# A change to a kernel

A Trainium2 kernel in raw Bass. Each change is traced through the code before it is run; then its result is given, and at the end why.

## The inputs

From the reference program:

~~~python
D_MODEL = 1024
BATCH = 1
SEQ = 512
DEPTH = 2
HG_HEADS = 4
HG_DIM = 128
HG_WIDTH = HG_HEADS * HG_DIM
HG_CHUNK = 64
NSA_HEADS = 8
NSA_KV_HEADS = 2
NSA_GROUP = NSA_HEADS // NSA_KV_HEADS
NSA_DIM = 64
NSA_WIDTH = NSA_HEADS * NSA_DIM
NSA_KV_WIDTH = NSA_KV_HEADS * NSA_DIM
CMP_LEN = 32
CMP_STRIDE = 16
CMP_HIDDEN = 256
SLC_LEN = 64
SLC_TOP = 16
SLC_QBLOCK = 32
WINDOW = 512
SWA_QBLOCK = 128
N_BRANCH = 3
MIX_WIDTH = HG_WIDTH + NSA_WIDTH
D_FF = ((8 * D_MODEL + 3 * 256 - 1) // (3 * 256)) * 256
ROPE_THETA = 10000.0
RMS_EPS = 1e-6
NEG = -1e30
FORCED_SCORE = 1e9
IN_SPLITS = (HG_WIDTH, HG_WIDTH, HG_WIDTH, HG_WIDTH, NSA_WIDTH,
             NSA_KV_WIDTH, NSA_KV_WIDTH, NSA_KV_WIDTH, NSA_KV_WIDTH, NSA_KV_WIDTH, NSA_KV_WIDTH,
             NSA_HEADS * N_BRANCH)
IN_WIDTH = sum(IN_SPLITS)
IN_SPLIT_POINTS = tuple(int(v) for v in np.cumsum(IN_SPLITS)[:-1])
DEPTH_2 = 1
HEAD_DIM = 64
FOX_HEADS = 8
FOX_WIDTH = FOX_HEADS * HEAD_DIM
DIFF_HEADS = 4
def setup_inputs(seed=0):
    out = dict(first_inputs(seed))
    for name, value in second_inputs(seed + 1).items():
        if name != "x":
            out[name + "_2"] = value
    return out
def setup_inputs(seed=0):
    import zlib
    import numpy as np
    out = dict(_drawn_inputs(seed))
    spreads = {}
    factors = {'hg_lb_logits': 5.621,
     'q_gain': 4.261,
     'k_gain': 4.115,
     'cmp_pe_k': 3.168,
     'g_mix_2': 3.455,
     'b_fgate_2': 4.58,
     'lambda_q2_2': 3.255,
     'lambda_k2_2': 8.0,
     'g_diff_sub_2': 7.875,
     'g_cross_2': 8.0,
     'g_mem_2': 8.0,
     'g_ffn_2': 2.915,
     'b_group_2': 8.0,
     'b_expert_2': 8.0,
     'g_final_2': 2.757}
    for name, (base, spread) in spreads.items():
        noise = np.random.default_rng([zlib.crc32(name.encode()), seed]).standard_normal(out[name].shape)
        drawn = base * np.exp(spread * noise) if base else spread * noise
        out[name] = __import__('jax').numpy.asarray(drawn.astype(out[name].dtype))
    for name, factor in factors.items():
        out[name] = (out[name] * factor).astype(out[name].dtype)
    return out
~~~

## The kernel

This version passes the check below. Parts that the changes do not touch are left out, as marked.

~~~python
from contextlib import ExitStack
import numpy as np
import concourse.bass as bass
from concourse import mybir
F32 = mybir.dt.float32
F32R = mybir.dt.float32r
BF16 = mybir.dt.bfloat16
I32 = mybir.dt.int32
ALU = mybir.AluOpType
ACT = mybir.ActivationFunctionType
AX = mybir.AxisListType
P = 128
T = 512
D = 1024
KO = D // P
QT = T // P
DEPTH = 2
HEADS = 8
CMP_N = (T - 32) // 16 + 1
FF = 2816
FFC = FF // P
RING = 4
MEM = 256
# ... lines 24 to 32 left out
T_CMP = 26
T_WO = 34
T_FFI = 42
T_FFO = 86
T_LAYER = 108
B_FQ, B_FK, B_FV, B_DQ, B_DK, B_DV, B_CK, B_CV = 0, 4, 8, 12, 16, 20, 24, 26
B_GA, B_AB, B_WO, B_CQ, B_CO, B_TILES = 28, 44, 52, 60, 62, 64
NTILES = DEPTH * T_LAYER + B_TILES
C_MIX, C_FFN, C_GN, C_QG, C_KG, C_PE, C_LB, NCOL = 0, 8, 16, 17, 18, 21, 85, 93
ARENA = 20480
LEVELS = 7
MISC = 8 * 24 + 2 * 2 * 64
# ... lines 45 to 52 left out
TWO_PI = 2 * np.pi
ROPES = 7
# ... lines 55 to 61 stand in the diff
    evac=20,
    f=4, ln=4, kd=4, kqexp=4, ediff=4, eexp=4, e=4, gram=16, at=16, qk=4,
# ... lines 64 to 66 left out
    qh=4, ql=4, kh=2, kl=2, dbuild=2, hid=2, kc=1, kce=1, vc=1, vcc=1,
    ket=3, kec=3, osum=4, oc=4, ds=3, s=3,
# ... lines 69 to 75 stand in the diff
def build(nc, ring_w, xT_in, cols_in, misc_in, tabs_in, masks_in, par_in, sel_in, pos_in, memT_in, gfin_in,
          w_gate, w_up, w_down, hm_dram, y_dram, out):
    ctx = ExitStack()
    with ctx:
        def sb(name, shape, dt=F32):
            return ctx.enter_context(nc.sbuf_tensor(name, shape, dt))
        PS = ctx.enter_context(nc.psum_tensor("PS", [P, 8, 512], F32))
        xT = sb("xT", [P, KO, T])
        def aliased(dt, *shapes):
            with ExitStack() as scope:
                return [scope.enter_context(nc.sbuf_tensor(name, shape, dt)) for name, shape in shapes]
        xh, xl = aliased(F32R, ("xh", [P, KO, T]), ("xl", [P, KO, T]))
        xraw = sb("xraw", [P, 2 * KO * T])
        xn = xraw[:, 0:KO * T].rearrange("p (a b) -> p a b", b=T)
        xr = xraw[:, KO * T:].rearrange("p (a b) -> p a b", b=T)
        wlo, = aliased(F32R, ("wlo", [P, RING, 1024]))
        ring = sb("ring", [P, RING, 1024])
        whi = sb("whi", [P, 2, 1024], F32R)
        wsm = sb("wsm", [P, 2, 7 * 24 + P], F32R)
        cols = sb("cols", [P, DEPTH, NCOL])
        lcol = sb("lcol", [P, NCOL])
        misc_all = sb("misc_all", [P, DEPTH, MISC])
        misc = sb("misc", [P, MISC])
# ... lines 99 to 102 left out
        eps = sb("eps", [P, 4])
        grp = eps[:, 2:4]
        sq2 = sb("sq2", [P, 2, T])
        lnb = sb("lnb", [P, T])
        cos, sin = tabs[:, 0:T], tabs[:, T:2 * T]
        ones_d, ones_h, ones_64, rotm, ident = (mats[:, i * P:i * P + P] for i in range(5))
# ... lines 109 to 111 left out
        arena_r, = aliased(F32R, ("arena_r", [P, ARENA]))
        arena = sb("arena", [P, ARENA])
        def at_(off, *shape):
            n = int(np.prod(shape))
            assert off + n <= ARENA, (off, n)
            v = arena[:, off:off + n]
            if len(shape) == 2:
                v = v.rearrange("p (a b) -> p a b", b=shape[1])
            elif len(shape) == 3:
                v = v.rearrange("p (a b c) -> p a b c", b=shape[1], c=shape[2])
            elif len(shape) == 4:
                v = v.rearrange("p (a b c d) -> p a b c d", b=shape[1], c=shape[2], d=shape[3])
            return v
# ... lines 125 to 132 left out
        kr = at_(17920, 2, T)
        Vn = at_(18944, 4, 256)
        VC = at_(19968, 2, 4, 64)
        E = at_(0, LEVELS, T)
        craw = at_(18944, 2, T)
        keT = at_(7680, 3, 4, P)
# ... lines 139 to 148 stand in the diff
        sga = at_(12288, 16, T)
        memn = at_(12288, KO, MEM)
        merged = sga[:, 0:8, :]
        LOADED = dict(G=8192, U=12288, D=16384)
        HIGH = dict(G=arena_r[:, 0:4096], U=arena_r[:, 4096:8192], D=xl[:, :, :].rearrange("p a b -> p (a b)"))
# ... lines 154 to 179 left out
        xs, = aliased(F32R, ("xs", [P, 2, 2, T]))
# ... lines 181 to 183 left out
        rstd = rrs[:, 0, :]
# ... lines 185 to 187 left out
        DB = ekb[:, :, :].rearrange("p (v a) (g s) -> p v a g s", a=2, g=2)
# ... lines 189 to 199 left out
        sems = {k: ctx.enter_context(nc.semaphore(k)) for k in EV}
# ... lines 201 to 205 left out
        a_ch = ctx.enter_context(nc.semaphore("a_ch"))
        v_ch = ctx.enter_context(nc.semaphore("v_ch"))
# ... lines 208 to 249 left out
        def lin(i, u, mult=1, c=0):
# ... lines 251 to 265 left out
        def nth(name, l, n):
            return l * EV[name] + (n + CREDIT.get(name, 0))
        def nsa_items():
            items = []
            for qt in range(QT):
# ... lines 271 to 279 left out
                for br in range(2):
                    for h in range(HEADS):
# ... lines 282 to 288 left out
                        full[br].append(dict(kind="full", n=n, sc=sc, nb=qt + 1, pv=pv,
                                             L=Lt[:, qt % 2, 8 + 8 * br + h:9 + 8 * br + h]))
# ... lines 291 to 300 left out
        def causal_item(kind, qt, q, kk, pv, L, extra=()):
# ... lines 302 to 373 left out
        LAG_T, LAG_V = 3, 4
# ... lines 375 to 394 left out
        def _(sp):
# ... lines 396 to 412 left out
            sp.wait_ge(sems["xs"], nth("xs", DEPTH, 8))
# ... lines 414 to 456 left out
                sp.dma_start(out[qt], yg[2 * qt]).then_inc(s_out, 16)
# ... lines 458 to 471 stand in the diff
                pool.wait_ge(sems["split"], base + t)
                pool.sem_inc(sems["whi"], 1)
                pool.sem_inc(sems["split"], 1)
# ... lines 475 to 487 left out
            with pool.Fori(0, DEPTH) as l:
                base = l * T_LAYER
                for t in range(T_FFI):
# ... lines 491 to 510 stand in the diff
                nc.gpsimd.tensor_copy(idxi[0:TB, u % 2:u % 2 + 1], tabx[:, i * 2 + u, :]).then_inc(MS["gx"], 1)
# ... lines 512 to 544 left out
        def _(act_e):
            def ln_exp_tables():
                if tables["set"] != "ln exp":
# ... lines 548 to 564 stand in the diff
                    for c in range(KO):
                        act_e.wait_ge(sems["xr"], nth("xr", l, 8 * m + c + 1))
                        nc.scalar.activation(xh[:, c, :], xr[:, c, :], ACT.Identity).then_inc(sems["xh"], 1)
            def late_norm(l):
                ln_exp_tables()
                for c in range(KO):
                    act_e.wait_ge(sems["h"], nth("h", l, c + 1))
# ... lines 572 to 578 stand in the diff
            ch = {"base": 0, "n": 0}
            def a_step():
                ch["n"] += 1
                return ch["base"] + ch["n"]
            def head_squares(l, h):
                if h >= 2:
# ... lines 585 to 590 stand in the diff
                nc.scalar.activation(qg[:, r % 2, 0:n], src, ACT.Identity, scale=gain)
                return nc.scalar.activation(sq2[:, r % 2, 0:n], src, ACT.Square)
            def evac(l, t):
# ... lines 594 to 605 left out
                else:
                    ins = nc.scalar.activation(craw[:, t - 18, :], src, ACT.Identity)
# ... lines 608 to 618 stand in the diff
                    ln_exp_tables()
                    act_e.wait_ge(sems["f"], nth("f", l, i + 1))
                    nc.scalar.activation(ftmp[:, i % 2, :], ftmp[:, i % 2, :], ACT.Ln).then_inc(sems["ln"], 1)
# ... lines 622 to 649 left out
                        act_e.wait_ge(sems["hn"], nth("hn", l, 4))
# ... lines 651 to 710 left out
                        act_e.wait_ge(sems["hn"], nth("hn", l, i - 1))
# ... lines 712 to 714 left out
                elif kind == "wh":
                    for k in range(4):
                        act_e.wait_ge(sems["hn"], nth("hn", l, k + 1))
# ... lines 718 to 720 left out
                elif kind == "ffn":
                    def body(j):
                        for u in range(2):
                            act_e.wait_ge(sems["scaled"], l * (2 * FFC) + j * 4 + (2 * u + 1))
                            act_e.wait_ge(sems["act"], l * FFC + j * 2 + (u + 1))
                            nc.scalar.activation(sq2[:, u, :], ftmp[:, u, :], ACT.Silu).then_inc(sems["silu"], 1)
                    tables["set"] = None
                    with act_e.Fori(0, FFC // 2) as j:
                        body(j)
# ... lines 730 to 736 stand in the diff
                    nc.scalar.activation(tabs[:, :], tabs[:, :], ACT.Sin).then_inc(sems["act_once"], 1)
                elif kind == "lam":
                    act_e.wait_ge(sems["dve_once"], ONCE["lam"])
                    nc.scalar.activation(small[:, 0:2], small[:, 0:2], ACT.Exp).then_inc(sems["act_once"], 1)
                elif kind == "feat":
# ... lines 742 to 767 left out
                elif kind == "tok":
                    t0, nt, dst, sem = TOK2[i]
                    act_e.wait_ge(sems["tile"], nth("tile", l, t0 + nt))
                    buf = {"fv": fv, "dv": dv, "cv": cvt}[sem]
# ... lines 772 to 923 left out
            for qt in range(QT):
# ... lines 925 to 928 left out
                nc.scalar.activation(small[:, 4 + qt:5 + qt], small[:, qt:qt + 1], ACT.Ln, scale=1.0 / D,
                                           bias=eps[:, 0:1]).then_inc(a_ch, 1)
# ... lines 931 to 934 left out
        def _(v):
            ch = {"base": 0, "n": 0}
            def v_step():
                ch["n"] += 1
                return ch["base"] + ch["n"]
            def low_parts(l, m):
                for c in range(KO):
                    v.wait_ge(sems["xh"], nth("xh", l, 8 * m + c + 1))
                    nc.vector.tensor_tensor(xl[:, c, :], xr[:, c, :], xh[:, c, :], ALU.subtract
                                            ).then_inc(sems["xn"], 1)
            def stream(l, k, tile, value, buf=None):
                buf = k % 2 if buf is None else buf
                v.wait_ge(sems["tile"], tile)
                nc.vector.tensor_copy(xs[:, buf, 0, :], value).then_inc(v_ch, 1)
                v.wait_ge(v_ch, v_step())
                nc.vector.tensor_tensor(xs[:, buf, 1, :], value, xs[:, buf, 0, :], ALU.subtract
                                        ).then_inc(sems["xs"], 1)
            def step(l, kind, i):
                if kind == "norm" and i == 1:
                    v.wait_ge(sems["sq"], nth("sq", l, 16))
                    for c in range(1, KO):
                        ins = nc.vector.tensor_tensor(sq8[:, 0, :], sq8[:, 0, :], sq8[:, c, :], ALU.add)
                        if c < KO - 1:
                            ins.then_inc(v_ch, 1)
# ... lines 959 to 964 stand in the diff
                        nc.vector.scalar_tensor_tensor(out=xr[:, c, :], in0=xT[:, c, :], scalar=lcol[:, g:g + 1],
# ... lines 966 to 971 stand in the diff
                                                  lcol[:, C_LB + i:C_LB + i + 1], ALU.mult, ALU.add).then_inc(v_ch, 1)
# ... lines 973 to 1027 left out
                elif kind == "rr":
                    n = T if i < 6 else CMP_N
                    cs, sn = (cos, sin) if i < 6 else (cos[:, 31::16], sin[:, 31::16])
                    dst = qr[:, i, :] if i < 4 else kr[:, i - 4, :] if i < 6 else kcr[:, 0:CMP_N]
# ... lines 1032 to 1098 left out
                                            ).then_inc(sems["hn"], 1)
# ... lines 1100 to 1111 left out
                elif kind == "ffn":
                    with v.Fori(0, FFC // 2) as j:
                        v.wait_ge(sems["rstd"], nth("rstd", l, 2))
                        for u in range(2):
                            v.wait_ge(sems["tile"], l * T_LAYER + j * 4 + (T_FFI + 2 * u + 1 + RING))
                            nc.vector.tensor_tensor(ftmp[:, u, :], PS[:, 2 * u, :], rstd, ALU.mult
                                                    ).then_inc(sems["scaled"], 1)
                            v.wait_ge(sems["tile"], l * T_LAYER + j * 4 + (T_FFI + 2 * u + 2 + RING))
                            nc.vector.tensor_tensor(gtmp[:, T * u:T * u + T], PS[:, 2 * u + 1, :], rstd, ALU.mult
                                                    ).then_inc(sems["scaled"], 1)
                            v.wait_ge(sems["scaled"], l * (2 * FFC) + j * 4 + (2 * u + 2))
                            v.wait_ge(sems["silu"], l * FFC + j * 2 + (u + 1))
                            nc.vector.tensor_tensor(act[:, j * 2 + u, :], sq2[:, u, :], gtmp[:, T * u:T * u + T],
                                                    ALU.mult).then_inc(sems["act"], 1)
                    with v.Fori(0, FFC // 2) as j:
                        v.wait_ge(sems["act"], nth("act", l, FFC))
                        for u in range(2):
                            v.wait_ge(sems["tile"], l * T_LAYER + j * 2 + (T_FFO + u - 1 + RING))
                            nc.vector.tensor_copy(xs[:, u, 0, :], act[:, j * 2 + u, :]).then_inc(sems["xsh"], 1)
# ... lines 1131 to 1137 stand in the diff
                    n = NORMS2[i][0]
                    v.wait_ge(sems["rstd"], nth("rstd", l, n + 1))
                    for c in range(KO):
                        g = (M_MIX, M_MEM, M_CROSS, M_FFN)[i] + c
                        buf, src, w = (xr, xT, T) if i in (0, 2) else (memn, memn, MEM) if i == 1 else (xn, xT, T)
                        nc.vector.scalar_tensor_tensor(out=buf[:, c, :], in0=src[:, c, :], scalar=par[:, g:g + 1],
                                                       in1=rstd[:, 0:w], op0=ALU.mult, op1=ALU.mult
                                                       ).then_inc(sems["xr" if i in (0, 2) else "xn"], 1)
# ... lines 1146 to 1207 left out
                elif kind == "rr":
# ... lines 1209 to 1211 left out
                    dst = dq[:, i, :] if i < 4 else dk[:, i - 4, :]
# ... lines 1213 to 1233 left out
                elif kind == "kouter":
                    if i == 0:
                        for k in range(8):
                            stream(l, k, nth("tile", l, B_WO + k - 1), merged[:, k, :])
                    else:
# ... lines 1239 to 1245 stand in the diff
                nc.vector.reciprocal(Rc[:, 0:16], Lt[:, qt % 2, 0:16]).then_inc(v_ch, 1)
                v.wait_ge(v_ch, v_step())
# ... lines 1248 to 1271 left out
            def cross_combine(l, qt):
# ... lines 1273 to 1276 left out
                                              ).then_inc(v_ch, 1)
# ... lines 1278 to 1284 stand in the diff
                                                   in1=xh[:, c, :], op0=ALU.mult, op1=ALU.subtract
                                                   ).then_inc(sems["xn"], 1)
                for c in range(KO):
                    if c < 7:
                        v.wait_ge(sems["res"], nth("res", l, 7 * n + c + 1))
                    else:
                        v.wait_ge(sems["tile"], nth("tile", l, last_tile))
# ... lines 1292 to 1297 stand in the diff
            def nsa_combine(l, last):
                qt, part = last
                b, bank = ((1, 5), (0, 7), (2, 6))[part]
                h = slice(8 * b, 8 * b + 8)
# ... lines 1302 to 1326 left out
            def attend(l, items, combine):
                for s in range(len(items) + LAG_V):
# ... lines 1329 to 1356 left out
                    if it:
# ... lines 1358 to 1362 left out
                        if it["kind"] == "mix":
                            src = PS[:, 3 + t % 2, 0:n].rearrange("p (a b) -> p a b", b=P)
                            if "cols" in it:
                                y, late = it["y"], it["mixn"] > 2 * QT - 2
# ... lines 1367 to 1382 left out
                                ins = nc.vector.tensor_copy(it["dst"], src)
# ... lines 1384 to 1402 left out
            def small_parts(value, n):
                nc.vector.tensor_copy(wsm[:, 0, 0:n], value).then_inc(v_ch, 1)
                v.wait_ge(v_ch, v_step())
                nc.vector.tensor_tensor(wsm[:, 1, 0:n], value, wsm[:, 0, 0:n], ALU.subtract).then_inc(v_ch, 1)
                v.wait_ge(v_ch, v_step())
# ... lines 1408 to 1420 left out
            nc.vector.tensor_scalar(cols[:, :, C_QG:C_QG + 1], cols[:, :, C_QG:C_QG + 1], 0.125, None, ALU.mult
                                    ).then_inc(s_pre, 1)
            v.wait_ge(s_pre, 4)
            v.sem_inc(sems["tile"], RING)
            v.sem_inc(sems["evac"], 2)
            v.sem_inc(sems["rrstd"], 1)
# ... lines 1427 to 1444 stand in the diff
                step2(kind, i)
# ... lines 1446 to 1672 left out
        def _(pe):
            mm = nc.tensor.matmul
            def mm3(out, a, b, start, stop):
                mm(out, a[0], b[0], start=start, stop=False)
                mm(out, a[0], b[1], start=False, stop=False)
                return mm(out, a[1], b[0], start=False, stop=stop)
            def weights(t, cols):
                return whi[:, t % 2, cols], wlo[:, t % RING, cols]
            def feature_major(l, out, t, wait, wait_low=None):
                if wait is None:
# ... lines 1683 to 1686 left out
                for c in range(KO):
                    pe.wait_ge(sems["xh"], nth("xh", l, wait + c + 1))
                    for w in weights(t, slice(c * P, c * P + P)):
                        mm(out, w, xh[:, c, :], start=(c == 0 and w.name == whi.name), stop=False)
                for c in range(KO):
                    pe.wait_ge(sems["xn"], nth("xn", l, (wait if wait_low is None else wait_low) + c + 1))
# ... lines 1693 to 1702 stand in the diff
                    feature_major(l, PS[:, i % 2, :], t, 0 if i == 0 else None).then_inc(sems["tile"], 1)
                elif kind == "hi":
                    if i == 0:
                        pe.wait_ge(sems["at"], nth("at", l, 16))
                    pe.wait_ge(sems["split"], nth("split", l, T_HI + i + 1))
# ... lines 1708 to 1716 left out
                    pe.wait_ge(sems["split"], nth("split", l, T_V + i + 1))
# ... lines 1718 to 1740 left out
                elif kind == "rs":
# ... lines 1742 to 1747 left out
                    dst = PS[:, 6, 0:n] if i < 6 else PS[:, 1, 256:256 + n]
                    mm(dst, ones_64, sq2[:, i % 2, 0:n], start=True, stop=True).then_inc(sems["stat"], 1)
                elif kind == "rr":
# ... lines 1751 to 1753 left out
                    dst = PS[:, 7, 0:n] if i < 6 else PS[:, 1, 384:384 + n]
# ... lines 1755 to 1766 left out
                elif kind == "cmph":
# ... lines 1768 to 1772 left out
                    for pr in range(16):
                        t = T_CMP + 4 * i + pr // 4
                        if pr % 4 == 0:
                            pe.wait_ge(sems["split"], nth("split", l, t + 1))
# ... lines 1777 to 1779 left out
                        for hc in range(2):
                            of = 186 * hc + 62 * (1 - part)
                            ins = mm(PS[:, 1 - i, of:of + 124],
                                     ring[:, t % RING, (pr % 4) * 256 + hc * P:(pr % 4) * 256 + hc * P + P],
                                     rhs, start=(pr == 0 and hc == 0), stop=(pr == 15), skip_group_check=True)
                        if pr % 4 == 3:
# ... lines 1786 to 1791 stand in the diff
                            ins = mm(PS[64 * g:64 * g + 64, 1, 0:CMP_N], w2k[:, 64 * hc:64 * hc + 64],
# ... lines 1793 to 1848 left out
                elif kind == "wout":
                    pe.wait_ge(sems["hn"], nth("hn", l, 4))
# ... lines 1851 to 1858 left out
                    kouter(l, T_WO + 4, T_WO + 4, 0, True, False, (2, 3, 5, 6, 7), 1)
# ... lines 1860 to 1873 stand in the diff
                            t = T_FFI + u
                            pe.wait_ge(sems["split"], l * T_LAYER + j * 4 + (t + 1))
                            if u % 2 == 0:
                                pe.wait_ge(sems["act"], l * FFC + j * 2 + (u // 2 + 1))
# ... lines 1878 to 1898 stand in the diff
                    pe.wait_ge(sems["evac"], nth("evac", l, i - 1))
                    if i in (16, 17):
                        for c in range(KO):
                            pe.wait_ge(sems["xn"], nth("xn", l, 8 + c + 1))
                            ins = mm(PS[:, i % 2, 0:MEM], ring[:, t % RING, c * P:c * P + P], memn[:, c, :],
# ... lines 1904 to 1912 left out
                elif kind == "tok":
# ... lines 1914 to 1918 left out
                        pe.wait_ge(sems["xn"], nth("xn", l, 16))
                    n, w = (4, T) if sem != "cv" else (2, MEM)
                    per = 1024 // w
                    for q in range(nt):
                        pe.wait_ge(sems["split"], nth("split", l, t0 + q + 1))
                        for k in range(per):
                            ko = per * q + k
                            for st in range(n):
                                o, toks, of = PS[:, 2 + st, 0:w], slice(st * P, st * P + P), slice(k * w, k * w + w)
# ... lines 1928 to 1949 left out
                elif kind == "merge":
# ... lines 1951 to 1953 left out
                    for c in range(8):
                        pe.wait_ge(sems["split"], nth("split", l, B_AB + c + 1))
# ... lines 1956 to 1958 left out
                        for k in range(8):
                            ins = mm3(PS[:, b + k // 4, :], weights(B_AB + c, slice(k * P, k * P + P)),
                                      (xh[:, k, :], xl[:, k, :]), start=(k % 4 == 0), stop=(k % 4 == 3))
                        ins.then_inc(sems["tile"], 1)
# ... lines 1963 to 1980 stand in the diff
                    pe.wait_ge(sems["xs"], nth("xs", l, k + 1))
                buf = k % 2 if buf is None else buf
                for c in chunks:
                    ins = mm3(PS[:, c, :], weights(t, slice(c * P, c * P + P)), (xs[:, buf, 0, :], xs[:, buf, 1, :]),
                              start=first, stop=bool(last))
                    if len(chunks) < 8:
# ... lines 1987 to 1996 stand in the diff
                pe.wait_ge(sems["mixtok"], nth("mixtok", l, it["mixn"]))
                for b in range(it["nb"]):
                    ins = nc.tensor.transpose(PS[:, 3 + t % 2, b * P:b * P + P], it["src"][:, b * P:b * P + P], ident)
# ... lines 2000 to 2043 left out
            def out_part(l, c, k, bank):
                t = T_WO + c // 2
                if k == 0:
                    pe.wait_ge(sems["split"], nth("split", l, t + 1))
                    if bank == 2 and c:
                        pe.wait_ge(sems["wadd"], nth("wadd", l, c))
                of = (c % 2 * 4 + k) * P
# ... lines 2051 to 2053 left out
            def gate_part(l, n):
                i, q = 18 + n // 4, n % 4
                t = tile2_of(i)
                if q == 0:
                    pe.wait_ge(sems["split"], nth("split", l, t + 1))
                    pe.wait_ge(sems["evac"], nth("evac", l, i))
                for c in (2 * q, 2 * q + 1):
                    ins = mm3(PS[:, 2, :], weights(t, slice(c * P, c * P + P)), (xh[:, c, :], xl[:, c, :]),
                              start=(c == 0), stop=(c == 7))
# ... lines 2063 to 2072 stand in the diff
            for kind, i in STEPS2:
                step2(kind, i)
            ones_b, before_b = maskb[:, K_ONES:K_ONES + P], maskb[:, K_BEFORE:K_BEFORE + P]
            for c in range(KO):
                pe.wait_ge(sems["xn"], nth("xn", DEPTH, 24 + c + 1))
# ... lines 2078 to 2114 left out
            def gate_up(w, bank, free, i, u):
                pe.wait_ge(MS["xev"], lin(i, u, 1, 1))
                pe.wait_ge(MS[free], lin(i, u, 1, 0))
                for k in range(4):
                    pe.wait_ge(MS["low" + w], lin(i, u, 4, k + 1))
                    for c in (2 * k, 2 * k + 1):
                        of = slice(T * (c % 2), T * (c % 2) + T)
# ... lines 2122 to 2133 left out
            def down(i, u):
# ... lines 2135 to 2137 left out
                for k in range(4):
# ... lines 2139 to 2142 left out
                    for j in range(2):
                        of = slice(T * j, T * j + T)
# ... lines 2145 to 2191 left out
NORMS2 = [(0, 0, 0), (1, None, None), (2, 1, 1), (3, 2, None)]
TOK2 = [(B_FV, 4, "fv", "fv"), (B_DV, 4, "dv", "dv"), (B_CV, 2, "cv", "cv")]
STEPS2 = (
    [("norm", 0), ("feat", 0), ("feat", 1), ("lam", 0), ("angles", 0)] + [("feat", i) for i in range(2, 7)]
    + [("trig", 0), ("feat", 7), ("flog", 0), ("tok", 0)]
    + [("feat", 8), ("feat", 9), ("rr", 0)]
    + [x for i in range(10, 16) for x in (("feat", i), ("rr", i - 9))] + [("tok", 1), ("rr", 7)]
# ... lines 2199 to 2209 stand in the diff
    out = np.zeros((NTILES, P, 1024), np.float32)
    for l in range(DEPTH):
        w, base = a["w_in"][l], l * T_LAYER
        hq, hf, hi, hg, nq, kc, vc, ks, vs, kw, vw = (w[:, o:o + n] for o, n in (
# ... lines 2214 to 2231 left out
        first = a["w_out"][l][0:4 * P].reshape(4, P, 4, 2, P)
# ... lines 2233 to 2238 left out
def block2_tiles(a, out):
    w = a["w_in_2"][0]
    base = DEPTH * T_LAYER
# ... lines 2242 to 2366 left out
~~~

## The check

Each version is built for the chip and then run in the instruction-level simulator with its race detector on. The run must end, and the outputs must be finite and agree with the reference within bounds. A version can fail by a data race, a semaphore race, a deadlock, NaN or inf, wrong values, a read of memory that it has not written, or a refusal by the build. The simulator fills memory that was never written with NaN and refuses most reads of bytes that still belong to an earlier tile.

## Change 1, to the kernel above

~~~diff
--- before.py
+++ after.py
@@ -55,7 +55,7 @@
 EV = dict(
     tile=T_LAYER,
     whi=T_LAYER, split=T_LAYER,
-    sq=16, sqsum=9, rstd=2, xr=8, xh=16, xn=16,
+    sq=16, sqsum=2, rstd=2, xr=8, xh=16, xn=16,
     xs=26, xsh=FFC, wh=4, wl=4, wadd=8, wpart=4,
     res=14, h=16,
     params=2,
@@ -69,7 +69,7 @@
     hsq=4, hst=4, hrs=4, hn=4,
     sc=72, mx=72, p=72, tr=76, pt=76, pv=72,
     ofree=12, mixtok=4,
-    silu=FFC, act=FFC, scaled=2 * FFC, sqadd=1,
+    silu=FFC, act=FFC, scaled=2 * FFC, sqadd=2,
     act_once=0, dve_once=0, yh=0, yl=0, sgs=0, b_in=0, sel=0, fl=0, fv=0, dv=0, cv=0, mrg=0, ms=0, msr=0)
 ONCE = dict(lam=1, trig=2, nck=3, lams=1, trigs=2, fls=3, selr=4)
 CREDIT = dict(tile=RING, evac=2, rrstd=1, rope=1, h=8, act=2)
@@ -139,10 +139,12 @@
         Sst = at_(7680 + 1536, 4, P)
         qst = [[arena_r[:, 1024 * j + T * g:1024 * j + T * g + T] if j < 3 else xl[:, g, :] for g in range(2)]
                for j in range(4)]
+        whi_wo, whi_last = (arena_r[:, o:o + 1024] for o in (0, 6144))
         woh = [arena_r[:, 9728 + T * k:9728 + T * k + T] for k in range(4)]
         wol = [xl[:, 2 + k, :] for k in range(4)]
         kst = [[[xh[:, 4 * br + 2 * g + part, :] for part in range(2)] for g in range(2)] for br in range(2)]
         act = at_(0, FFC, T)
+        sqe = at_(0, KO, T)
         sq8 = at_(7168, KO, T)
         fq, fk, fv = at_(0, 4, T), at_(2048, 4, T), at_(4096, 4, T)
         dq, dk, dv = at_(6144, 4, T), at_(8192, 4, T), at_(10240, 4, T)
@@ -458,14 +460,16 @@
             sp.wait_ge(s_out, 16 * QT)
         @block.gpsimd
         def _(pool):
-            def split(base, t):
+            def split(base, t, second=None):
                 pool.wait_ge(slot[t % RING], base * (16 // RING) + 16 * (t // RING + 1))
-                pool.wait_ge(sems["tile"], base + (t - 1 + RING))
+                hi = whi[:, t % 2, :] if second is None else second
+                if second is None:
+                    pool.wait_ge(sems["tile"], base + (t - 1 + RING))
                 pool.sem_inc(g_ch, 1)
-                nc.gpsimd.tensor_scalar(whi[:, t % 2, :], ring[:, t % RING, :], 1.0, 0.0, ALU.mult, ALU.add
+                nc.gpsimd.tensor_scalar(hi, ring[:, t % RING, :], 1.0, 0.0, ALU.mult, ALU.add
                                         ).then_inc(sems["whi"], 1)
                 pool.wait_ge(sems["whi"], base + (t + 1))
-                nc.gpsimd.tensor_tensor(wlo[:, t % RING, :], ring[:, t % RING, :], whi[:, t % 2, :], ALU.subtract
+                nc.gpsimd.tensor_tensor(wlo[:, t % RING, :], ring[:, t % RING, :], hi, ALU.subtract
                                         ).then_inc(sems["split"], 1)
             def unsplit(base, t):
                 pool.wait_ge(slot[t % RING], base * (16 // RING) + 16 * (t // RING + 1))
@@ -491,20 +495,28 @@
                     for j, at in enumerate(DECAYED_AT):
                         if at == t:
                             decayed(l, j // 2, j % 2)
-                    (unsplit if T_CMP <= t < T_WO else split)(base, t)
+                    if T_CMP <= t < T_WO:
+                        unsplit(base, t)
+                    else:
+                        split(base, t, whi_wo if t == T_FFI - 1 else None)
                 split(base, T_FFI)
                 split(base, T_FFI + 1)
-                with pool.Fori(0, 16) as j:
+                with pool.Fori(0, 15) as j:
                     for u in range(4):
                         split(base + j * 4, T_FFI + 2 + u)
+                for t in range(T_LAYER - 4, T_LAYER):
+                    split(base, t, whi_last if t == T_LAYER - 1 else None)
             with pool.Fori(0, 6) as j:
                 for u in range(4):
                     split(j * 4 + DEPTH * T_LAYER, u)
             for t in range(B_CK, B_GA):
                 unsplit(DEPTH * T_LAYER, t)
-            with pool.Fori(0, (B_TILES - B_GA) // 4) as j:
+            with pool.Fori(0, (B_WO + 4 - B_GA) // 4) as j:
                 for u in range(4):
                     split(j * 4 + DEPTH * T_LAYER, B_GA + u)
+            with pool.Fori(0, 2) as j:
+                for u in range(4):
+                    split(j * 4 + DEPTH * T_LAYER, B_WO + 4 + u, whi_last if u == 3 else None)
             def gather(i, u):
                 pool.wait_ge(MS["xt"], lin(i, u, 1, -1))
                 pool.sem_inc(MS["go"], 1)
@@ -548,17 +560,22 @@
                     act_e.preload_act_table_set("natural_log_exp_and_others")
                 tables["set"] = "ln exp"
             tables = {"set": None}
-            def norm_rstd(l, n, hn, m, src=xT, w=T, bank=0):
+            def norm_rstd(l, n, hn, m, mem=False):
                 ln_exp_tables()
+                w = MEM if mem else T
                 for c in range(KO):
                     if hn is not None:
                         act_e.wait_ge(sems["h"], nth("h", l, 8 * hn + c + 1 - 8))
-                    i = 8 * n + c
-                    if c >= 2:
-                        act_e.wait_ge(sems["sqsum"], nth("sqsum", l, i - 1))
-                    nc.scalar.activation(sq2[:, c % 2, 0:w], src[:, c, :], ACT.Square).then_inc(sems["sq"], 1)
-                act_e.wait_ge(sems["sqsum"], nth("sqsum", l, 8 * n + 8))
-                nc.scalar.activation(lnb[:, 0:w], PS[:, bank, 0:w], ACT.Ln, bias=eps[:, 0:1]).then_inc(a_ch, 1)
+                    if mem:
+                        if c >= 2:
+                            act_e.wait_ge(sems["sqsum"], nth("sqsum", l, c))
+                        dst, src = sq2[:, c % 2, 0:w], memn[:, c, :]
+                    else:
+                        dst, src = sqe[:, c, :], xT[:, c, :]
+                    nc.scalar.activation(dst, src, ACT.Square).then_inc(sems["sq"], 1)
+                act_e.wait_ge(sems["sqsum"], nth("sqsum", l, (1, 9, 10, 11)[n]))
+                nc.scalar.activation(lnb[:, 0:w], PS[:, 6 if mem else 0, 0:w], ACT.Ln, bias=eps[:, 0:1]
+                                     ).then_inc(a_ch, 1)
                 act_e.wait_ge(a_ch, a_step())
                 nc.scalar.activation(rstd[:, 0:w], lnb[:, 0:w], ACT.Exp, scale=-0.5).then_inc(sems["rstd"], 1)
                 if m is not None:
@@ -572,7 +589,7 @@
                     nc.scalar.activation(xh[:, c, :], xT[:, c, :], ACT.Identity, scale=lcol[:, C_FFN + c:C_FFN + c + 1]
                                          ).then_inc(sems["xh"], 1)
                     nc.scalar.activation(sq8[:, c, :], xT[:, c, :], ACT.Square).then_inc(sems["sq"], 1)
-                act_e.wait_ge(sems["sqsum"], nth("sqsum", l, 9))
+                act_e.wait_ge(sems["sqsum"], nth("sqsum", l, 2))
                 nc.scalar.activation(lnb[:, :], PS[:, 4, :], ACT.Ln, bias=eps[:, 0:1]).then_inc(a_ch, 1)
                 act_e.wait_ge(a_ch, a_step())
                 nc.scalar.activation(rstd[:, :], lnb[:, :], ACT.Exp, scale=-0.5).then_inc(sems["rstd"], 1)
@@ -585,6 +602,8 @@
                     act_e.wait_ge(sems["hst"], nth("hst", l, h - 1))
                 nc.scalar.activation(sq2[:, h % 2, :], mixT[:, h, :], ACT.Square).then_inc(sems["hsq"], 1)
             def rope_evac(l, r, src, n):
+                if r == 0:
+                    act_e.wait_ge(sems["params"], nth("params", l, 1))
                 if r >= 2:
                     act_e.wait_ge(sems["qn"], nth("qn", l, r - 1))
                 gain = lcol[:, C_QG:C_QG + 1] if r < 4 else lcol[:, C_KG + (r - 3) % 3:C_KG + (r - 3) % 3 + 1]
@@ -608,11 +627,10 @@
                 ins.then_inc(sems["evac"], 1)
             def step(l, kind, i):
                 if kind == "norm" and i == 1:
+                    act_e.wait_ge(sems["params"], nth("params", l, 1))
                     late_norm(l)
                 elif kind == "norm":
                     norm_rstd(l, i, i, i)
-                    if i == 0:
-                        act_e.wait_ge(sems["params"], nth("params", l, 2))
                 elif kind == "feat":
                     evac(l, i)
                 elif kind == "gate_h":
@@ -730,7 +748,7 @@
             def step2(kind, i):
                 l = DEPTH
                 if kind == "norm":
-                    norm_rstd(l, *NORMS2[i], **(dict(src=memn, w=MEM, bank=6) if i == 1 else {}))
+                    norm_rstd(l, *NORMS2[i], mem=i == 1)
                 elif kind == "trig":
                     act_e.wait_ge(sems["dve_once"], ONCE["trig"])
                     tables["set"] = None
@@ -959,6 +977,7 @@
                             v.wait_ge(v_ch, v_step())
                     ins.then_inc(sems["sqadd"], 1)
                 elif kind == "norm":
+                    v.wait_ge(sems["params"], nth("params", l, 1))
                     v.wait_ge(sems["rstd"], nth("rstd", l, i + 1))
                     for c in range(KO):
                         g = C_MIX + c
@@ -966,6 +985,9 @@
                                                        in1=rstd[:, :], op0=ALU.mult, op1=ALU.mult
                                                        ).then_inc(sems["xr"], 1)
                     low_parts(l, i)
+                    nc.vector.tensor_copy(misc[:, :], misc_all[:, l, :]).then_inc(sems["params"], 1)
+                    v.wait_ge(sems["params"], nth("params", l, 2))
+                    small_parts(misc[:, 0:192], 192)
                 elif kind == "gate_h":
                     v.wait_ge(sems["evac"], nth("evac", l, i + 1))
                     nc.vector.tensor_scalar(ftmp[:, i % 2, :], kT[:, i, :], lcol[:, C_LB + 4 + i:C_LB + 5 + i],
@@ -1131,7 +1153,8 @@
                             v.wait_ge(sems["xsh"], l * FFC + j * 2 + (u + 1))
                             nc.vector.tensor_tensor(xs[:, u, 1, :], act[:, j * 2 + u, :], xs[:, u, 0, :], ALU.subtract
                                                     ).then_inc(sems["xs"], 1)
-                    residual(l, 1, T_FFO + FFC)
+                    nc.vector.tensor_copy(lcol[:, :], cols[:, 1, :]).then_inc(sems["params"], 1)
+                    residual(l, 1, T_FFO + FFC, sums=(l + 1, 0, 0))
             def step2(kind, i):
                 l = DEPTH
                 if kind == "norm":
@@ -1239,7 +1262,7 @@
                         v.wait_ge(sems["pt"], nth("pt", l, 72 + 20))
                         for k in range(2):
                             stream(l, k, nth("tile", l, B_CO + k - 1), coT[:, k, :])
-                    residual(l, i, (B_WO + 8, B_CO + 2)[i])
+                    residual(l, i, (B_WO + 8, B_CO + 2)[i], sums=(l, 2 + i, 1 + i))
             def by_head(x, d):
                 return x.rearrange("p (h d) -> p h d", d=d)
             def block2_combine(l, qt):
@@ -1278,7 +1301,15 @@
                 v.wait_ge(v_ch, v_step())
                 nc.vector.sem_inc(sems["mixtok"], 1)
                 nc.vector.sem_inc(sems["ofree"], 1)
-            def residual(l, n, last_tile, late=None):
+            def add_squares(l, n, j, c):
+                v.wait_ge(sems["sq"], nth("sq", l, 8 * n + c + 1))
+                ins = nc.vector.tensor_tensor(sqe[:, 0, :], sqe[:, 0, :], sqe[:, c, :], ALU.add)
+                if c < 6:
+                    ins.then_inc(v_ch, 1)
+                    v.wait_ge(v_ch, v_step())
+                else:
+                    ins.then_inc(sems["sqadd"], 1)
+            def residual(l, n, last_tile, late=None, sums=None):
                 def low(c):
                     v.wait_ge(sems["xh"], nth("xh", l, late[0] + c + 1))
                     nc.vector.scalar_tensor_tensor(out=xl[:, c, :], in0=xT[:, c, :], scalar=late[1][:, c:c + 1],
@@ -1292,6 +1323,10 @@
                     nc.vector.tensor_tensor(xT[:, c, :], xT[:, c, :], PS[:, c, :], ALU.add).then_inc(sems["h"], 1)
                     if late and c >= 2:
                         low(c - 2)
+                    if sums and c >= 3:
+                        add_squares(*sums, c - 2)
+                if sums:
+                    add_squares(*sums, 6)
                 if late:
                     low(6)
                     low(7)
@@ -1427,18 +1462,18 @@
             v.sem_inc(sems["rope"], 1)
             v.sem_inc(sems["h"], 8)
             v.sem_inc(sems["act"], 2)
+            nc.vector.tensor_copy(lcol[:, :], cols[:, 0, :]).then_inc(sems["params"], 1)
+            for c in range(1, 7):
+                add_squares(0, 0, 0, c)
+            assert ch["n"] == V_FIRST, ch["n"]
             with v.Fori(0, DEPTH) as l:
                 ch["n"] = 0
-                ch["base"] = l * V_CH
-                nc.vector.tensor_copy(lcol[:, :], cols[:, l, :]).then_inc(sems["params"], 1)
-                nc.vector.tensor_copy(misc[:, :], misc_all[:, l, :]).then_inc(sems["params"], 1)
-                v.wait_ge(sems["params"], nth("params", l, 2))
-                small_parts(misc[:, 0:192], 192)
+                ch["base"] = l * V_CH + V_FIRST
                 for kind, i in DVE_STEPS:
                     step(l, kind, i)
                 assert ch["n"] == V_CH, ch["n"]
             ch["n"] = 0
-            ch["base"] = DEPTH * V_CH
+            ch["base"] = DEPTH * V_CH + V_FIRST
             v.wait_ge(sems["b_in"], 48)
             small_parts(par[:, M_WF:M_WF + 64], 64)
             for kind, i in STEPS2:
@@ -1693,10 +1728,7 @@
                     ins = mm(out, whi[:, t % 2, c * P:c * P + P], xl[:, c, :], start=False, stop=(c == 7))
                 return ins
             def step(l, kind, i):
-                if kind == "norm" and i == 0:
-                    for c in range(EARLY, KO):
-                        square_sum(l, i, c)
-                elif kind == "feat":
+                if kind == "feat":
                     t = tile_of(i)
                     pe.wait_ge(sems["split"], nth("split", l, t + 1))
                     pe.wait_ge(sems["evac"], nth("evac", l, i - 1))
@@ -1786,6 +1818,7 @@
                             ins.then_inc(sems["tile"], 1)
                 elif kind == "cmpo":
                     pe.wait_ge(sems["hid"], nth("hid", l, 2))
+                    pe.wait_ge(sems["params"], nth("params", l, 2))
                     w2k, w2v = misc[:, 192:320], misc[:, 320:448]
                     for g in range(2):
                         for hc in range(2):
@@ -1860,14 +1893,14 @@
                     pe.wait_ge(sems["pt"], nth("pt", l, EV["pt"]))
                     pe.wait_ge(sems["wadd"], nth("wadd", l, 8))
                     kouter(l, T_WO + 4, T_WO + 4, 0, True, False, (4, 0, 1), 1).then_inc(sems["tile"], 1)
-                    for k in range(5, 8):
-                        kouter(l, T_WO + k, T_WO + k, k - 4, False, k == 7, buf=(k + 1) % 2)
+                    kouter(l, T_WO + 5, T_WO + 5, 1, False, False, buf=0)
+                    kouter_pair(l, T_WO + 6, 2, False, whi_wo, buf=1)
                 elif kind == "ffn":
                     for u in range(4):
                         pe.wait_ge(sems["split"], nth("split", l, T_FFI + u + 1))
                         feature_major(l, PS[:, u, :], T_FFI + u, 8 if u == 0 else None).then_inc(sems["tile"], 1)
                         if u == 1:
-                            pe.wait_ge(sems["sqadd"], nth("sqadd", l, 1))
+                            pe.wait_ge(sems["sqadd"], nth("sqadd", l, 2))
                             mm(PS[:, 4, :], ones_d, sq8[:, 0, :], start=True, stop=True).then_inc(sems["sqsum"], 1)
                     with pe.Fori(1, FFC // 2) as j:
                         for u in range(4):
@@ -1878,21 +1911,27 @@
                             feature_major(l, PS[:, u, :], t, None).then_inc(sems["tile"], 1)
                     pe.wait_ge(sems["act"], nth("act", l, FFC))
                     kouter(l, T_FFO, T_FFO, 4, True, False)
-                    with pe.Fori(0, 5) as j:
+                    with pe.Fori(0, 4) as j:
                         for u in range(4):
                             t = T_FFO + 1 + u
                             pe.wait_ge(sems["split"], l * T_LAYER + j * 4 + (t + 1))
                             pe.wait_ge(sems["xs"], l * EV["xs"] + j * 4 + (4 + 2 + u))
                             kouter(l, None, t, 5 + u, False, False)
-                    kouter(l, T_FFO + FFC - 1, T_FFO + FFC - 1, 4 + FFC - 1, False, (l + 1, 0))
+                    for k in range(17, FFC - 2):
+                        kouter(l, T_FFO + k, T_FFO + k, 4 + k, False, False)
+                    kouter_pair(l, T_FFO + FFC - 2, 4 + FFC - 2, False, whi_last)
+                    mean_square(l + 1, 0, 1)
             def step2(kind, i):
                 l = DEPTH
                 if kind == "norm":
-                    n, w = NORMS2[i][0], MEM if i == 1 else T
                     if i == 1:
                         pe.wait_ge(sems["act_once"], ONCE["fls"])
-                    for c in range(0 if i == 1 else EARLY, KO):
-                        square_sum(l, n, c, 6 if i == 1 else 0, w)
+                        for c in range(KO):
+                            pe.wait_ge(sems["sq"], nth("sq", l, 8 + c + 1))
+                            mm(PS[:, 6, 0:MEM], ones_d, sq2[:, c % 2, 0:MEM], start=(c == 0), stop=(c == 7)
+                               ).then_inc(sems["sqsum"], 1)
+                    elif i:
+                        mean_square(l, i, i)
                 elif kind == "feat":
                     t = tile2_of(i)
                     pe.wait_ge(sems["split"], nth("split", l, t + 1))
@@ -1963,18 +2002,34 @@
                 elif kind == "kouter":
                     if i == 0:
                         pe.wait_ge(sems["ofree"], nth("ofree", l, 4))
-                        for k in range(8):
-                            kouter(l, B_WO + k, B_WO + k, k, k == 0, k == 7 and (l, 2))
+                        for k in range(6):
+                            kouter(l, B_WO + k, B_WO + k, k, k == 0, False)
+                        kouter_pair(l, B_WO + 6, 6, False, whi_last)
                     else:
                         pe.wait_ge(sems["p"], nth("p", l, 80))
                         pe.wait_ge(sems["pt"], nth("pt", l, 72 + 20))
                         pe.wait_ge(sems["ofree"], nth("ofree", l, 8))
-                        for k in range(2):
-                            kouter(l, B_CO + k, B_CO + k, 8 + k, k == 0, k == 1 and (l, 3))
-            def square_sum(l, n, c, bank=0, w=T):
-                pe.wait_ge(sems["sq"], nth("sq", l, 8 * n + c + 1))
-                mm(PS[:, bank, 0:w], ones_d, sq2[:, c % 2, 0:w], start=(c == 0), stop=(c == 7)
-                   ).then_inc(sems["sqsum"], 1)
+                        kouter_pair(l, B_CO, 8, True, whi_last)
+            def mean_square(l, n, j):
+                pe.wait_ge(sems["sqadd"], nth("sqadd", l, j))
+                mm(PS[:, 0, :], ones_d, sqe[:, 0, :], start=True, stop=False)
+                pe.wait_ge(sems["sq"], nth("sq", l, 8 * n + 8))
+                mm(PS[:, 0, :], ones_d, sqe[:, 7, :], start=False, stop=True).then_inc(sems["sqsum"], 1)
+            def kouter_pair(l, t, k, first, second, buf=None):
+                buf = k % 2 if buf is None else buf
+                halves = ((whi[:, t % 2, :], t, buf), (second, t + 1, 1 - buf))
+                for j, c in PAIR:
+                    hi, w, b = halves[j]
+                    if c == 0:
+                        pe.wait_ge(sems["split"], nth("split", l, w + 1))
+                        pe.wait_ge(sems["xs"], nth("xs", l, k + j + 1))
+                    of = slice(c * P, c * P + P)
+                    ins = mm3(PS[:, c, :], (hi[:, of], wlo[:, w % RING, of]), (xs[:, b, 0, :], xs[:, b, 1, :]),
+                              start=first and j == 0, stop=j == 1)
+                    if c == 7:
+                        ins.then_inc(sems["tile"], 1)
+                    elif j:
+                        ins.then_inc(sems["res"], 1)
             def kouter(l, wait_t, t, k, first, last, chunks=range(8), buf=None):
                 if wait_t is not None:
                     pe.wait_ge(sems["split"], nth("split", l, wait_t + 1))
@@ -1987,10 +2042,6 @@
                         continue
                     if c == 7:
                         ins.then_inc(sems["tile"], 1)
-                    elif last:
-                        ins.then_inc(sems["res"], 1)
-                    if isinstance(last, tuple) and c >= KO - EARLY:
-                        square_sum(*last, c - (KO - EARLY))
                 return ins
             def turn_mix(l, it):
                 t = it["t"]
@@ -2063,10 +2114,8 @@
                 if q == 3:
                     ins.then_inc(sems["tile"], 1)
             pe.wait_ge(s_in, 16 * NIN)
-            for c in range(EARLY):
-                square_sum(0, 0, c)
+            mean_square(0, 0, 1)
             with pe.Fori(0, DEPTH) as l:
-                pe.wait_ge(sems["params"], nth("params", l, 2))
                 for kind, i in PE_STEPS:
                     step(l, kind, i)
             pe.wait_ge(sems["b_in"], 48)
@@ -2199,11 +2248,12 @@
     + [("norm", 1), ("sel", 0), ("feat", 16), ("feat", 17), ("tok", 2), ("selr", 0)]
     + [("attention", 0), ("merge", 0), ("kouter", 0), ("norm", 2), ("feat", 34), ("feat", 35), ("cross", 0),
        ("kouter", 1), ("norm", 3)])
-EARLY = 5
+PAIR = [(0, 0), (0, 1)] + [x for c in range(2, 8) for x in ((0, c), (1, c - 2))] + [(1, 6), (1, 7)]
 PARAMS2_AT = 204
 DECAYED_AT = [7, 9, 13, 13, 17, 17, 20, 20]
 A_CH = 2 + ROPES + 4
-V_CH = 61 + 2 + 4 + 12 + 6
+V_FIRST = 5
+V_CH = 61 + 2 + 4 + 12 + 6 + V_FIRST
 def lhs_tile(w):
     return w.reshape(KO, P, -1).transpose(1, 0, 2)
 def ring_tiles(a):
~~~

### Trace

1. Hunks in order.
- `EV`: `sqsum` 9 to 2, `sqadd` 1 to 2.
- Buffers: `whi_wo` = `arena_r[0:1024]`, `whi_last` = `arena_r[6144:7168]`, `sqe` = arena 0..4096.
- Pool `split`: optional high-part buffer, without the `tile` wait. Tiles 41, 107, B_WO+7 and B_CO+1 use it; loops are recut.
- ACT `norm_rstd`: squares go to `sqe`, or `sq2` for memory; new `sqsum` counts; `params` waits move.
- DVE: `add_squares`, `sums` in `residual`, `lcol` and `misc` copies moved, `V_FIRST`.
- PE: `mean_square`, `kouter_pair`, a `params` wait in `cmpo`; `square_sum` and the `last` increments go.
- Constants: `PAIR` replaces `EARLY`; `V_CH` grows by 5.

2. Square counts. A layer gives `sq` 8 for norm 0 and 8 for the late norm, so 16. DVE adds c=1..6 into `sqe[:, 0, :]`, the sixth raising `sqadd`; the late sum raises it again: 2 per layer. `mean_square(0, 0, 1)` waits 1, the late matmul waits `nth("sqadd", l, 2)`, and the call closing layer 1 waits 2*2+1 = 5. Block 2 waits offsets 2 and 3 for norms 2 and 3; the calls `sums=(l, 2 + i, 1 + i)` supply them. The counts agree.

3. `sqsum`. A layer gives 1 from `mean_square` and 1 late. Block 2 gives 1, eight from memory, then two more: totals 1, 9, 10, 11, as the tuple states. Memory square c waits `sqsum` c. The matmul of c-2 is increment 1+(c-1) = c, so `sq2[:, c % 2]` is free. This closes.

4. Does the sum include all eight chunks? DVE sums 0..6. PE multiplies `ones_d` by `sqe[:, 0, :]` with `start=True`, waits `sq` for `8 * n + 8`, and accumulates `sqe[:, 7, :]` with `stop=True`. The Trainium skill's PSUM page says the first matmul of a group clears and later ones add. The sum is complete.

5. DVE chain. Adds c=1..5 each raise `v_ch` and are waited on, which that engine's read-after-write needs. That is 5 before the loop, equal to `V_FIRST`, and 5 at each layer end, equal to the growth of `V_CH`. `small_parts` was already counted inside a layer and stays there. The bases add `V_FIRST`.

6. Can the residual deadlock against ACT? At c=3 DVE has raised `h` for chunks 0..3 and waits for square 1. ACT's next-layer norm waits h = 16(l+1)+c+1; after layer 0's first residual h is 16, so c=0 needs 17, the first increment. After c=7 the sixth add needs h for chunk 6, already given. In block 2 the ACT norms likewise follow the residual's `h`. No cycle appears in the printed lines.

7. Is `sqe` written over live `act`? `act[0..7]` spans 0..4096. The first `h` of the second residual follows `res`, raised by the pair's (1, 0), which waited for `xs` l*26+26. That is the last low subtract, so every `act` read is finished. PE reads only `xs`, `wlo`, `whi` and `whi_last` (6144..7168), disjoint from `sqe`.

8. Bank 0. DVE reads it for chunk 0, then PE overwrites it in `mean_square`, which waits `sqadd`, after h, square and sum. The next feature matmul into bank 0 waits `xh`, made after `rstd`, hence after ACT read the bank. No collision.

9. `whi_wo` lies on `qst[0]`. Does split(41), lacking the `tile` wait, destroy live queries? Pool passes split(40) first, whose wait is `base + 39 + RING`: 39 tiles done, thus tile 38 = T_WO+4. That `tile` increment sits on the `(4, 0, 1)` chunks, after PE waits `pt` 76. PE completes matmuls in program order, so the score matmuls are finished. Later `act[0]` writes follow the residual's wait on the pair's final tile. Closed.

10. `whi_last` at tile 107 lies on `act[12]` and `act[13]`. split(106) waits 105 tiles, so T_FFO+18 is done and `act[18]` was consumed; 12 and 13 came earlier. B_WO+7 follows split(58), which waits for tile B_WO+4, in the output projection after attention; `dq` is finished. B_CO+1 follows split(62), which waits through tile 60, so the previous content (tile 59) was read. Cross-attention buffers in left-out lines could lie at 6144; that allocation is not printed.

11. `kouter_pair`, FFN: t=106, k=24. Halves are `whi[0]`, `wlo[2]`, buf 0, then `whi_last`, `wlo[3]`, buf 1. `xs` waits are 25 and 26. PAIR runs (0,0),(0,1),(0,2),(1,0),...,(0,7),(1,5),(1,6),(1,7): each bank gets half 0 before half 1, and `res` rises seven times in bank order. Two `tile` increments occur at c=7. In `wout`, t=40 uses buf 1 and 41 buf 0, the old parities, with `xs` 3 and 4.
DVE streams: B_WO+7 waits only for tile B_WO+5, B_CO+1 only for tile B_CO-1, so filling both buffers needs no tile of the pair. The `wout` stream call is left out.
The FFN kouters cover k=0, 1..16, 17..19 and the pair, 22 in all. Pool covers 44..103 then 104..107; in block 2, 28..55 then 56..63. All tiles are covered.

12. Reuse of `whi`: split(42) writes slot 0 after tile 40, whose increment follows (0,7), the last read of that slot. split(43) waits for tile 41. Operands stay F32R in SBUF, written by Pool as F32R, legal for `mm3`.

13. Params. The order is lcol 0, misc 0, lcol 1, misc 1, spare lcol: counts 1..5 match `nth("params", l, 1)` and `2`. `cols[:, 1, :]` overwrites `lcol` after `rstd` 2, itself after ACT's late-norm reads. `misc` in `cmpo` has its own wait. `small_parts` now follows the `xn` increments, so `xn` alone no longer orders `wsm` for PE. The reading step and its waits are left out; later DVE signals such as `at` may cover it.

14. Early arena reuse. Layer writes at 0..4096 by ACT follow `rstd`, thus `sqsum` and both `sqe` reads. The expert stage places `HIGH` G on 0..4096; its writer is left out, though routing needs norm 3.

15. The riskiest new access is the Pool write of `whi_wo` over `qst[0]`, closed by split(40)'s `tile` wait and `pe.wait_ge(sems["pt"], nth("pt", l, EV["pt"]))`. No printed line yields a fault. What remains is unseen arena allocation and `wsm` ordering, where a data race would be the likeliest failure. The forecast is a pass.

Verdict before the run: it passes the check (chance of passing: 77 in 100).

### Result

The version passed the check. It also gave the right result on a Trainium2 chip.

## Why change 1 passed

A near version failed with a data race:

~~~text
RaceCondition: Single-core race (core 0)
READ(arena) without proper synchronization with prior op WRITE(arena) which is DVE instruction #502, but this READ is only synchronized with DVE instructions through #495.
Prior Instruction I-5666 : DVE TensorTensor wait:S[v_ch]>=R[DVE_tmp_5663] out=[dt.float32@arena_set+7168:[[20480, 128], [1, 512]]] in=[dt.float32@arena_set+7168:[[20480, 128], [1, 512]], dt.float32@arena_set+10752:[[20480, 128], [1, 512]]] op=AluOpType.add  update:S[sqadd]++1
[cut]
~~~

From that version to this one:

~~~diff
--- before.py
+++ after.py
@@ -1901,5 +1901,5 @@
                         feature_major(l, PS[:, u, :], T_FFI + u, 8 if u == 0 else None).then_inc(sems["tile"], 1)
                         if u == 1:
-                            pe.wait_ge(sems["sqadd"], nth("sqadd", l, 1))
+                            pe.wait_ge(sems["sqadd"], nth("sqadd", l, 2))
                             mm(PS[:, 4, :], ones_d, sq8[:, 0, :], start=True, stop=True).then_inc(sems["sqsum"], 1)
                     with pe.Fori(1, FFC // 2) as j:
~~~

The place most easily broken is the counter `sqadd`, which two sums now share. `EV` goes to `sqadd=2`: the early sum, from `add_squares`, raises it first in each layer, and the late sum over `sq8` raises it second. The late matmul `mm(PS[:, 4, :], ones_d, sq8[:, 0, :], ...)` therefore needs `nth("sqadd", l, 2)`.

The near version waits `nth("sqadd", l, 1)`. In layer 0 that is 1, which `mean_square(0, 0, 1)` already waited for; in layer 1 it is 3, met by the sum at the end of layer 0. The wait adds no order with the late adds.

The message fits. The prior write is at arena 7168, which is `sq8[:, 0, :]`, and its second input at 10752 = 7168 + 7*512 is chunk 7: the last late add, the one with `update:S[sqadd]++1`. The read is synchronized through DVE #495 while that write is #502, a gap of seven, the number of adds in `range(1, KO)`. The reader is cut off; likely it is that matmul.

The deciding rule comes from the code: a wait on a counter that alone is to order a producer's write must name at least the count that producer reaches. What the near version gives on a chip was not run; this version ran right there.

The trace in hindsight. Step 2 decided it: it counts two `sqadd` increments per layer and has the late matmul wait for the second, the one line that separates the near version. Recounted, the waits are 1, then 2 and 3 around layer 0, 4 and 5 around layer 1, and 6 and 7 in block 2, each met by its own sum.



Step 10 (cross-attention buffers), step 11 (the `wout` stream call), step 13 (readers of `wsm`) and step 14 (the writer of `HIGH`) rested on left-out lines. The passing run shows no race there in the simulator; the chip result shows only right values in that run.

To carry over. When a change adds a second producer to a semaphore already in use, recount every existing wait on it: an old threshold may now be met by the new, earlier increment while its own producer has not finished.
